# A change to a kernel

A Trainium2 kernel in raw Bass. Each change is traced through the code before it is run; then its result is given, and at the end why.

## The inputs

From the reference program:

~~~python
D_MODEL = 2048
BATCH = 1
SEQ = 512
DEPTH = 1
N_MEM = 256
MEM_HEADS = 4
MEM_HEAD_DIM = 128
MEM_WIDTH = MEM_HEADS * MEM_HEAD_DIM
MLA_HEADS = 8
QK_NOPE = 128
QK_ROPE = 64
V_HEAD = 128
Q_LORA = 512
KV_LORA = 512
ROPE_THETA = 10000.0
MAX_POS_OFFSET = 4096
Q_BLOCK = 128
MLA_WIDTH = MLA_HEADS * V_HEAD
LRU_WIDTH = 1024
LRU_BLOCKS = 8
LRU_BLOCK_DIM = LRU_WIDTH // LRU_BLOCKS
CONV_WIDTH = 4
CONV_PAD_LEFT = 2
LRU_C = 8.0
MIX_WIDTH = MLA_WIDTH + LRU_WIDTH
SPLIT_CQ = Q_LORA
SPLIT_CKV = SPLIT_CQ + KV_LORA
SPLIT_KPE = SPLIT_CKV + QK_ROPE
SPLIT_LRUX = SPLIT_KPE + LRU_WIDTH
IN_WIDTH = SPLIT_LRUX + LRU_WIDTH
PEER_HEADS = 8
N_KEYS = 128
N_EXPERTS = N_KEYS * N_KEYS
PEER_QUERY = 256
PEER_HALF = PEER_QUERY // 2
PEER_TOPK = 16
TOKEN_BLOCK = 128
DN_ALPHA = (2.0 * DEPTH) ** 0.25
DN_BETA = (8.0 * DEPTH) ** -0.25
LN_EPS = 1e-5
RMS_EPS = 1e-6
kernel_name = "hybrid_mla_rglru_peer_encoder"
~~~

The reference program's inputs, by name, type and shape:

~~~text
x: float32 [1, 512, 2048]
mem: float32 [1, 256, 2048]
positions: int32 [1, 512]
in_ln_g: float32 [2048]
in_ln_b: float32 [2048]
w_in: float32 [1, 2048, 3136]
q_norm_g: float32 [1, 512]
w_uq: float32 [1, 512, 1536]
kv_norm_g: float32 [1, 512]
w_ukv: float32 [1, 512, 2048]
conv_w: float32 [1, 4, 1024]
conv_b: float32 [1, 1024]
lru_wa: float32 [1, 2, 8, 128, 128]
lru_ba: float32 [1, 2, 1024]
lru_wx: float32 [1, 2, 8, 128, 128]
lru_bx: float32 [1, 2, 1024]
lru_lambda: float32 [1, 2, 1024]
attn_out_g: float32 [1, 1024]
lru_out_g: float32 [1, 1024]
w_out: float32 [1, 2048, 2048]
ln1_g: float32 [1, 2048]
ln1_b: float32 [1, 2048]
w_mq: float32 [1, 2048, 512]
w_mk: float32 [1, 2048, 512]
w_mv: float32 [1, 2048, 512]
w_mo: float32 [1, 512, 2048]
ln2_g: float32 [1, 2048]
ln2_b: float32 [1, 2048]
w_pq: float32 [1, 2048, 2048]
sub_keys1: float32 [1, 128, 128]
sub_keys2: float32 [1, 128, 128]
peer_u: float32 [1, 16384, 2048]
peer_v: float32 [1, 16384, 2048]
ln3_g: float32 [1, 2048]
ln3_b: float32 [1, 2048]
~~~

## The kernel

This version passes the check below. Parts that the changes do not touch are left out, as marked.

~~~python
import math
from contextlib import ExitStack
import numpy as np
import concourse.bass as bass
from concourse import mybir
F32 = mybir.dt.float32
I32 = mybir.dt.int32
U32 = mybir.dt.uint32
ALU = mybir.AluOpType
ACT = mybir.ActivationFunctionType
AX = mybir.AxisListType.X
P = 128
D = 2048
S = 512
NB = S // P
KT = D // P
MEM = 256
MH = 4
HEADS = 8
NOPE = 128
ROPE = 64
LORA = 512
LW = 1024
NL = LW // P
PH = 8
NK = 128
TOPK = 16
HK = PH * TOPK
HALVES = 2 * PH
CQ, CKV, KPE, LRUX = 512, 1024, 1088, 2112
ALPHA = 2.0 ** 0.25
LN_EPS = 1e-5
RMS_EPS = 1e-6
ATT_SCALE = (NOPE + ROPE) ** -0.5
MEM_SCALE = 128.0 ** -0.5
TW = 1024
NW = 8
BANK = 512
ARENA = 53184
C_CONVW, C_CONVB, C_BA, C_BX, C_LAM, C_QG, C_KVG, C_AG, C_LG, C_FREQ, C_SIGN = 0, 32, 40, 56, 72, 88, 92, 96, 104, 112, 113
NCOL = 114
TWO_PI_A = 6.28125
TWO_PI_B = float(np.float32(round((2 * math.pi - TWO_PI_A) * 2 ** 20) / 2 ** 20))
TWO_PI_C = float(2 * math.pi - TWO_PI_A - TWO_PI_B)
ROUND = 12582912.0
SCORE_BANKS = [4, 5, 2, 3]
QUAD = [0, 1, 2, 3]
DB = 2
DT = DB * P
# ... lines 50 to 56 stand in the diff
FIRST = [sum(TILES[:g]) for g in range(4)]
GCAP = max(TILES)
PQ_AFTER = [2, 5, 8, 11]
TURN_AFTER = 17
ONEHOT_FROM = 19
RSTEPS = 2 * HK // 4
HALVES_BEFORE = 34
ROWS_BEFORE = HALVES_BEFORE // 2 + 1
POSITIONS = sum(TILES) - TILES[0] + sum(TILES)
def half_pos(k):
    return 3 + (k - HALVES_BEFORE) * (POSITIONS - 6) // (2 * RSTEPS - HALVES_BEFORE)
ROUTE_POS = {8: 2, 15: 3}
W_UNITS = ([f"mix0.{h}.{c}" for h in range(2) for c in QUAD] + ["mix2.0", "b0.q", "mix2.1"]
           + [f"b0.wo{c}" for c in QUAD] + ["mix2.2", "b0.pq0", "mix2.3", "b0.pq1"] + [f"mix31.{c}" for c in QUAD]
           + ["b0.pq2", "d.q", "b0.pq3"] + [f"d.wo{c}" for c in QUAD] + ["b1.q", "d.pq0"]
           + [f"b1.wo{c}" for c in QUAD] + ["d.pq1", "d.pq2", "d.pq3"])
for _t in range(TILES[0]):
    W_UNITS.append(f"U0.{_t}")
    if _t in PQ_AFTER:
        W_UNITS.append(f"b1.pq{PQ_AFTER.index(_t)}")
for _g in range(4):
    W_UNITS += [f"V{_g}.{c}.{l}" for c in QUAD for l in range(TILES[_g] // ET)]
    if _g < 3:
        W_UNITS += [f"U{_g + 1}.{t}" for t in range(TILES[_g + 1])]
def weigh_pos(q):
    if q < TILES[0] // 8:
        return (0, 1, 2, 3, 5)[q]
    g = max(k for k in range(4) if FIRST[k] // 8 <= q)
    i = q - FIRST[g] // 8
    start = sum(TILES[:g]) + sum(TILES[1:g])
    return start + 12 + 8 * i if 8 * i + 8 < TILES[g] else start + TILES[g]
GATES_AFTER = {q: 2 * sum(1 for k in range(2 * RSTEPS) if half_pos(k) < weigh_pos(q - 2)) + 5 for q in range(5, NK // 8)}
def pairs_of(unit):
    if unit[:4] == "mix0":
        return 2
    return 1 if unit[0] in "UV" or ".wo" in unit else 4
W_AT, _n = {}, 0
for _u in W_UNITS:
    _n += pairs_of(_u)
    W_AT[_u] = _n
PE_STEPS = ([f"b0.x1T{q}" for q in QUAD] + ["b0.qT", "b0.sc", "b0.pT", "b0.pv"] + [f"b0.x2T{q}" for q in QUAD]
            + ["b0.pqT0", "b0.key0", "b0.pqT1", "b0.key1", "b0.pqT2", "b0.key2"]
# ... lines 99 to 139 left out
        self.eng, self.sem, self.base, self.k, self.outer = eng, sem, 0, 0, []
# ... lines 141 to 153 left out
def build(nc, x, memT, pos, cols_d, w_once, w_mix, w_row, w_feat, wq_pairs, lru_w, keysT, gains, peer_u, peer_v,
          peer_ut, peer_vt, gates_d, out):
    N_ONCE = w_once.shape[0]
    with ExitStack() as ctx:
        def sem(name):
            return ctx.enter_context(nc.semaphore(name))
# ... lines 160 to 162 left out
        def place(name, cols, at=None, dt=F32):
            at = at0[0] if at is None else at
            at0[0] = at + cols
            assert at + cols <= ARENA, (name, at + cols)
            v = arena[:, at:at + cols]
            return v if dt == F32 else v.bitcast(dt)
# ... lines 169 to 175 left out
        W2 = [W[:, s * PW:(s + 1) * PW] for s in range(SLOTS)]
        KM = place("KM", MH * MEM, 32768)
        VM = place("VM", 2 * 512, 33792)
        C = place("C", 8 * S, 34816)
        GAIN_G, GAIN_B = C[:, 0:D], C[:, D:2 * D]
        SC, SC2, MISC = 38912, 43008, 51712
        at0[0] = SC
        COS, SINS, KR = (place(n, S) for n in ("cos", "sins", "kr"))
        RS = place("rs", S)
        SQ = [place(f"sq{e}", S) for e in range(2)]
        TMP, TMP2 = place("tmp", S), place("tmp2", S)
        assert at0[0] == SC2
        LX = [place(f"lx{e}", S + 4) for e in range(2)]
        XC1 = [place(f"xc{e}", S) for e in range(2)]
        LWT = [place(f"lw{e}", 4 * P) for e in range(2)]
        R_ = [place(f"r{d}", S) for d in range(2)]
        I_ = [place(f"i{d}", S) for d in range(2)]
        D_ = [place(f"d{d}", S) for d in range(2)]
        H_ = [place(f"h{d}", S) for d in range(2)]
        at0[0] = SC2
        WQ = place("wq", 1536)
        at0[0] += 512
        QN = [place(f"qn{e}", S) for e in range(2)]
        QR = place("qr", S)
        PM = [place(f"pm{e}", S) for e in range(4)]
        PT = place("pt", 4 * S)
        VH = [place(f"vh{e}", 4 * P) for e in range(2)]
        assert at0[0] == MISC
        UB = [place("u0", D, 8192), place("u1", D, 10240), place("u2", D, SC2)]
        VB = [place("v0", D, 12288), place("v1", D, 16384), place("v2", D, SC2 + 2 * D)]
        ACC = place("acc", D, 14336)
        ACC1 = X[:, 0:D]
        XTD = place("xT dense", DB * D, 18432)
        SCR1 = place("dense scratch", 2048, 22528)
        QTD, OTD = SCR1[:, 0:1024], SCR1[:, 1024:2048]
        QF = [SCR1[:, e * 1024:(e + 1) * 1024] for e in range(2)]
        OH = [SCR1[:, e * 1024:(e + 1) * 1024] for e in range(2)]
        G = place("g", GCAP * DT, 32768)
        XT = place("xT", D, SC)
        PR, PRT = place("pr", 1024), place("prT", 1024)
        QB = [PR[:, e * 512:(e + 1) * 512] for e in range(2)]
        QT, OT = PRT[:, 0:512], PRT[:, 512:1024]
        assert at0[0] == SC2 and 32768 + GCAP * DT <= SC2
# ... lines 219 to 225 stand in the diff
        CAND = place("cand", CH * TOPK)
        EQ = CAND
        TV = place("top values", 2 * CH)
        TI = place("top index", 2 * CH, dt=U32)
        TIF = place("top index as float", 2 * CH)
        CP = place("chosen places", CH, dt=U32)
        CA = place("first part", CH, dt=U32)
        CB = place("second part", CH, dt=U32)
        CAF, CBF = place("caf", CH), place("cbf", CH)
        S1, S2 = place("s1", CH), place("s2", CH)
        CV, GATE = place("chosen sums", HK), place("gate", HK)
        IDX = place("idx", DB * HK, dt=I32)
        GATE4 = place("gates", NB * HK)
        S1D, S2D = place("first keys", DB * HK), place("second keys", DB * HK)
        assert at0[0] <= MISC
        at0[0] = MISC
        IDENT = place("ident", P)
        ONES = place("ones", P)
        IOTA = place("iota", NK)
        C4 = place("c4", 16)
        SM = place("small", 256)
        DOT = [place(f"dot{e}", 4) for e in range(2)]
        GEL = [place(f"gel{e}", 4) for e in range(2)]
        AV = [place(f"act{e}", 4) for e in range(2)]
        TB = arena[:, at0[0]:at0[0] + 3 * DT]
        assert at0[0] + 3 * DT <= ARENA
        COLS = place("cols", NCOL)
        KEYS = place("keys", 2 * NK)
        STATS, MV, RSTD, NEWTON = SM[:, 0:24], SM[:, 24:26], SM[:, 26:27], SM[:, 27:28]
        GS, GR = SM[:, 48:50], SM[:, 56:58]
        STATS3 = [SM[:, 112 + 24 * e:136 + 24 * e] for e in range(2)]
        MV3, RSTD3, NEWTON3 = SM[:, 200:204], SM[:, 204:206], SM[:, 206:208]
        LM = [SM[:, 64 + 16 * k:80 + 16 * k] for k in range(6)]
        MX, NMX, RSUM, RINV = ([SM[:, 64 + 16 * u + 4 * k:68 + 16 * u + 4 * k] for u in range(3)] for k in range(4))
        MX2 = [SM[:, 160 + 8 * e:161 + 8 * e] for e in range(4)]
        NM2 = [SM[:, 161 + 8 * e:162 + 8 * e] for e in range(4)]
        RSM2 = [SM[:, 162 + 8 * e:163 + 8 * e] for e in range(4)]
        RI2 = [SM[:, 163 + 8 * e:164 + 8 * e] for e in range(4)]
        ps = ctx.enter_context(nc.psum_tensor("ps", [P, 8, BANK], F32))
        def bank(k, n=BANK):
            return ps[:, k, 0:n]
        def two_banks(k):
            return ps[:, k:k + 2, :].rearrange("p a n -> p (a n)")
        def col(k):
            return COLS[:, k:k + 1]
        def feature(kt):
            return Y4[:, :, bass.ds(kt, 1), :].rearrange("p b a t -> p b (a t)")
        def by_block(v):
            return v.rearrange("p (b t) -> p b t", b=NB)
        def xrow(b):
            return X[:, b * D:(b + 1) * D]
        consts_set = sem("consts_set")
        consts2_set = sem("consts2_set")
        cols_in = sem("cols_in")
        keys_in = sem("keys_in")
        x_in = [sem(f"x_in{b}") for b in range(NB)]
        mem_in = [sem(f"mem_in{e}") for e in range(2)]
        pos_in = sem("pos_in")
        gain0_in, gain1_in, gain2_in, gain3_in = (sem(f"gain{k}_in") for k in range(4))
        w_full = [sem(f"w_full{s}") for s in range(NW)]
        w_used = sem("w_used")
        mem_ev = sem("mem_ev")
        ln0_done = sem("ln0_done")
        x0T_mm, x0T_ev = sem("x0T_mm"), sem("x0T_ev")
        lw_full = [sem(f"lw_full{e}") for e in range(2)]
        r_mm = sem("r_mm")
        xbank_free, gbank_free, rbank_free = sem("xbank_free"), sem("gbank_free"), sem("rbank_free")
        conv_done, lru_done, u_ready = sem("conv_done"), sem("lru_done"), sem("u_ready")
        tanh_done, lam_abs, lam_exp = sem("tanh_done"), sem("lam_abs"), sem("lam_exp")
        angle, rope_tab = sem("angle"), sem("rope_tab")
        l2_ev = sem("l2_ev")
        rms_sq, rms_added, rms_sum = sem("rms_sq"), sem("rms_added"), sem("rms_sum")
        rms_mm, rms_done = sem("rms_mm"), sem("rms_done")
        kr_done = sem("kr_done")
        kv_ev = sem("kv_ev")
        wq_full = sem("wq_full")
        qpe_mm, qn_mm, qn_ev, qr_done = sem("qpe_mm"), sem("qn_mm"), sem("qn_ev"), sem("qr_done")
        s_mm, nmx_done, exp_done, p_done = sem("s_mm"), sem("nmx_done"), sem("exp_done"), sem("p_done")
        t_mm, pt_ev, pv_mm, o_ev, vh_done = sem("t_mm"), sem("pt_ev"), sem("pv_mm"), sem("o_ev"), sem("vh_done")
        wb_full = [sem(f"wb_full{s}") for s in range(SLOTS)]
        wb_used = sem("wb_used")
        steps_mm, steps_ev, steps_dv = sem("steps_mm"), sem("steps_ev"), sem("steps_dv")
        u_full = [sem(f"u_full{e}") for e in range(3)]
        v_full = [sem(f"v_full{e}") for e in range(3)]
        u_free, v_free = sem("u_free"), sem("v_free")
        gel_done, act_done = sem("gel_done"), sem("act_done")
# ... lines 312 to 318 stand in the diff
        y_ready, y_out = sem("y_ready"), sem("y_out")
        pool_tick = sem("pool_tick")
        dve_done, dve_tick, act_tick = sem("dve_done"), sem("dve_tick"), sem("act_tick")
        block = ctx.enter_context(nc.Block())
        @block.sync
        def _(sp):
            half = KT * MEM // 2
            sp.dma_start(MEMT[:, 0:half], memT[:, 0:half]).then_inc(mem_in[0], 16)
            sp.dma_start(W[:, 0:TW], w_once[0]).then_inc(w_full[0], 16)
            sp.dma_start(MEMT[:, half:2 * half], memT[:, half:2 * half]).then_inc(mem_in[1], 16)
            sp.dma_start(COLS, cols_d).then_inc(cols_in, 16)
            for s in range(1, NW):
                sp.dma_start(W[:, s * TW:(s + 1) * TW], w_once[s]).then_inc(w_full[s], 16)
            def load_x(b):
                sp.dma_start(X[:, b * D:(b + 1) * D], x[b * P:(b + 1) * P, :]).then_inc(x_in[b], 16)
            load_x(0)
            sp.dma_start(GAIN_G, gains[0:1, :].partition_broadcast(P)).then_inc(gain0_in, 16)
            sp.dma_start(GAIN_B, gains[1:2, :].partition_broadcast(P)).then_inc(gain0_in, 16)
            for s in range(NW):
                sp.wait_ge(w_used, s + 1)
                sp.dma_start(W[:, s * TW:(s + 1) * TW], w_once[NW + s]).then_inc(w_full[s], 16)
                if s < 3:
                    load_x(s + 1)
            sp.dma_start(KEYS, keysT).then_inc(keys_in, 16)
            sp.dma_start(TMP.bitcast(I32), pos.partition_broadcast(P)).then_inc(pos_in, 16)
            with sp.Fori(2, N_ONCE // NW) as i:
                for s in range(NW):
                    sp.wait_ge(w_used, i * NW + (s - NW + 1))
                    sp.dma_start(W[:, s * TW:(s + 1) * TW],
                                 w_once[bass.ds(i * NW + s, 1), :, :].rearrange("t p n -> p (t n)")
                                 ).then_inc(w_full[s], 16)
            done = N_ONCE // NW * NW
            for t in range(done, N_ONCE):
                sp.wait_ge(w_used, t - NW + 1)
                sp.dma_start(W[:, (t - done) * TW:(t - done + 1) * TW], w_once[t]).then_inc(w_full[t - done], 16)
            at = [0]
            def pair(src, unit):
                n = at[0]
                s = (n + 1) % SLOTS
                if n < SLOTS:
                    sp.wait_ge(w_used, N_ONCE - 2 * SLOTS + 2 + 2 * n)
                else:
                    sp.wait_ge(wb_used, n - SLOTS + 1)
                sp.dma_start(W2[s], src).then_inc(wb_full[s], 16)
                at[0] += 1
                assert at[0] <= W_AT[unit] and at[0] > W_AT[unit] - pairs_of(unit), (unit, at)
            def pairs(src, first, count, unit):
                for k in range(first, first + count):
                    pair(src[k], unit)
            MQ, MO, PQ = 0, 4, 8
            for h in range(2):
                for c in QUAD:
                    pairs(w_mix, 4 * c + 2 * h, 2, f"mix0.{h}.{c}")
            pairs(w_mix, 0, 4, "mix2.0")
            pairs(w_row, MQ, 4, "b0.q")
            pairs(w_mix, 4, 4, "mix2.1")
            for c in QUAD:
                pairs(w_row, MO + c, 1, f"b0.wo{c}")
            pairs(w_mix, 8, 4, "mix2.2")
            pairs(w_row, PQ, 4, "b0.pq0")
            pairs(w_mix, 12, 4, "mix2.3")
            pairs(w_row, PQ + 4, 4, "b0.pq1")
            for c in QUAD:
                pairs(w_mix, 4 * c, 4, f"mix31.{c}")
            pairs(w_row, PQ + 8, 4, "b0.pq2")
            pairs(w_feat, 0, 4, "d.q")
            pairs(w_row, PQ + 12, 4, "b0.pq3")
            for c in QUAD:
                pairs(w_row, MO + c, 1, f"d.wo{c}")
            pairs(w_row, MQ, 4, "b1.q")
            pairs(w_feat, 4, 4, "d.pq0")
            for c in QUAD:
                pairs(w_row, MO + c, 1, f"b1.wo{c}")
            for c in (1, 2, 3):
                pairs(w_feat, 4 + 4 * c, 4, f"d.pq{c}")
            def load_gates(q):
                if q >= 2:
                    sp.wait_ge(g_ready, q - 1)
                sp.dma_start(WD[q % 2].rearrange("p (g n) -> p g n", g=DT // TG),
# ... lines 398 to 411 stand in the diff
                    load_gates(2)
                if p == TILES[0] + 4:
                    load_gates(3)
                if p == TILES[0] + 6:
                    load_gates(4)
                start = 0
                for g in range(4):
                    if p == start + 2 * TILES[g] + SLOTS and g == 2:
                        sp.wait_ge(wb_used, W_AT[f"V2.3.{TILES[2] // ET - 1}"])
                        sp.dma_start(GAIN3_G, gains[6:7, :].partition_broadcast(P)).then_inc(gain3_in, 16)
                        sp.dma_start(GAIN3_B, gains[7:8, :].partition_broadcast(P)).then_inc(gain3_in, 16)
                    start += 2 * TILES[g]
            p = 0
            for g in range(4):
                for t in range(TILES[g]):
                    pair(peer_ut[FIRST[g] + t], f"U{g}.{t}")
                    if g == 0 and t in PQ_AFTER:
                        c = PQ_AFTER.index(t)
                        pairs(w_row, PQ + 4 * c, 4, f"b1.pq{c}")
                    beside(p)
                    p += 1
                for c in QUAD:
                    for l in range(TILES[g] // ET):
                        pair(peer_vt[(FIRST[g] // ET + l) * 4 + c], f"V{g}.{c}.{l}")
                        beside(p)
                        p += 1
            sp.wait_ge(y_ready, 1)
            sp.dma_start(out[0:P, :], ACC).then_inc(y_out, 16)
            sp.wait_ge(y_ready, 2)
            sp.dma_start(out[P:2 * P, :], ACC1).then_inc(y_out, 16)
            for b in (2, 3):
                for half in range(2):
                    sp.wait_ge(y_ready, 2 * b + half - 1)
                    cols = slice(half * D // 2, (half + 1) * D // 2)
                    sp.dma_start(out[b * P:(b + 1) * P, cols], xrow(b)[:, cols]).then_inc(y_out, 16)
            sp.wait_ge(y_out, 16 * 6)
        @block.gpsimd
        def _(pool):
            pool.memset(IDENT, 0.0).then_inc(consts_set, 1)
            pool.memset(ONES, 1.0).then_inc(consts_set, 1)
            for e in range(2):
                pool.memset(LX[e], 0.0).then_inc(consts_set, 1)
            pool.iota(IOTA, pattern=[[1, NK]], base=0, channel_multiplier=0,
                      allow_small_or_imprecise_dtypes=True).then_inc(consts_set, 1)
            pool.wait_ge(consts_set, 5)
            pool.affine_select(out=IDENT, in_=IDENT, compare_op=ALU.not_equal, fill=1.0, base=0,
                               pattern=[[-1, P]], channel_multiplier=1).then_inc(consts2_set, 1)
            for n in range(NL):
                if n >= 2:
                    pool.wait_ge(r_mm, n - 1)
                pool.dma_start(LWT[n % 2], lru_w[n]).then_inc(lw_full[n % 2], 16)
            pool.wait_ge(lru_done, NL + 1)
            pool.dma_start(WQ, wq_pairs[0]).then_inc(wq_full, 16)
            pool.wait_ge(kv_ev, 16)
            def copy_v(hp):
                for e in range(2):
                    pool.wait_ge(pv_mm, hp * 2 + (e + 1))
                    pool.sem_inc(pool_tick, 1)
                    pool.tensor_copy(VH[e].rearrange("p (t v) -> p t v", t=4),
                                     V.rearrange("p (t w) -> p t w", t=4)[:, :, bass.ds(hp * 256 + e * P, P)]
                                     ).then_inc(vh_done, 1)
            with pool.Fori(0, HEADS // 2 - 1) as hp:
                copy_v(hp)
                pool.wait_ge(qn_mm, hp * 2 + 2)
                pool.sem_inc(pool_tick, 1)
                pool.dma_start(WQ, wq_pairs[bass.ds(hp + 1, 1), :, :].rearrange("a p n -> p (a n)")
                               ).then_inc(wq_full, 16)
            copy_v(HEADS // 2 - 1)
            pool.wait_ge(qn_mm, HEADS)
            pool.dma_start(GAIN_G, gains[4:5, :].partition_broadcast(P)).then_inc(gain2_in, 16)
            pool.dma_start(GAIN_B, gains[5:6, :].partition_broadcast(P)).then_inc(gain2_in, 16)
            pool.wait_ge(pv_mm, HEADS + 2)
            pool.dma_start(GAIN1_G, gains[2:3, :].partition_broadcast(P)).then_inc(gain1_in, 16)
            pool.dma_start(GAIN1_B, gains[3:4, :].partition_broadcast(P)).then_inc(gain1_in, 16)
            def load_gates(q):
                pool.wait_ge(g_ready, q - 1)
                pool.dma_start(WD[q % 2].rearrange("p (g n) -> p g n", g=DT // TG),
                               gates_d[:, :, q * 8 * TG:(q + 1) * 8 * TG].rearrange("g p n -> p g n")
                               ).then_inc(wd_in_late[q % 2], 16)
            def u_row(r):
                e, before = U_TURNS[r]
                if r % 32 == 0:
                    pool.wait_ge(idx_ready, r // 32 + 1)
# ... lines 495 to 501 stand in the diff
                e, before = V_TURNS[r]
                if before is not None:
                    pool.wait_ge(v_free, before + 1)
                elif e == 1:
                    pool.wait_ge(wb_used, W_AT["mix0.1.3"])
                elif e == 2:
                    pool.wait_ge(sk_free, 16)
                pool.indirect_dma_start(VB[e], None, peer_v, bass.IndirectOffsetOnAxis(ap=IDX[:, r:r + 1], axis=0)
                                        ).then_inc(v_full[e], 16)
            for s in range(4):
                u_row(s)
            for j in range(RSTEPS):
                for s in range(4):
                    if j + 1 < RSTEPS:
                        u_row(4 * j + 4 + s)
                    v_row(4 * j + s)
                    for q in range(5, NK // 8):
                        if GATES_AFTER[q] == 4 * j + s:
                            load_gates(q)
        @block.tensor
        def _(pe):
            def tile_wait(t, ahead=0):
                pe.wait_ge(w_full[t % NW], ahead * (16 // NW) + 16 * (t // NW + 1))
            def tile(t):
                return W[:, (t % NW) * TW:(t % NW + 1) * TW]
            pe.sem_inc(t_mm, 4)
            pe.sem_inc(pv_mm, 2)
            t = 0
            for h in range(MH):
                for half in range(2):
                    tile_wait(t)
                    if h == 0:
                        pe.wait_ge(mem_in[half], 16)
                    for k in range(8):
                        kt = half * 8 + k
                        last = pe.matmul(bank(h, MEM), tile(t)[:, k * P:(k + 1) * P], MEMT[:, kt * MEM:(kt + 1) * MEM],
                                         start=(kt == 0), stop=(kt == KT - 1))
                    last.then_inc(w_used, 1)
                    t += 1
            for j in range(8):
                tile_wait(t)
# ... lines 543 to 563 left out
            def from_x0(out_ap, t, ahead):
                for half in range(2):
                    tile_wait(t + half, ahead)
                    for k in range(8):
                        kt = half * 8 + k
                        last = pe.matmul(out_ap, tile(t + half)[:, k * P:(k + 1) * P], A[:, kt * S:(kt + 1) * S],
# ... lines 570 to 618 left out
            for half in range(2):
                if half:
# ... lines 621 to 686 left out
            def wpair():
                n = at[0]
                pe.wait_ge(wb_full[(n + 1) % SLOTS], 16 * (n // SLOTS + 1))
                return W2[(n + 1) % SLOTS]
# ... lines 691 to 759 left out
            def b_keys(b, c):
                evicted(f"b{b}.pqT{c}")
                for k in range(4):
                    last = pe.matmul(ps[:, 7, k * P:(k + 1) * P], QT[:, k * P:(k + 1) * P],
                                     KEYS[:, (k % 2) * NK:(k % 2 + 1) * NK], start=True, stop=True)
# ... lines 765 to 774 left out
            def d_features(k, unit):
                for f in range(4):
                    w = wpair()
                    for kt in range(KT):
                        last = pe.matmul(ps[:, k + f // 2, (f % 2) * DT:(f % 2 + 1) * DT], w[:, kt * P:(kt + 1) * P],
                                         XTD[:, kt * DT:(kt + 1) * DT], start=(kt == 0), stop=(kt == KT - 1))
                    used(last, unit)
            def d_queries():
# ... lines 783 to 786 left out
                for tb in range(DB):
                    for h in range(MH):
                        last = pe.matmul(ps[:, 2 * tb + h // 2, (h % 2) * MEM:(h % 2 + 1) * MEM],
                                         QTD[:, h * DT + tb * P:h * DT + (tb + 1) * P], KM[:, h * MEM:(h + 1) * MEM],
                                         start=True, stop=True)
                    did(last, f"d.sc{tb}")
            def d_memory():
# ... lines 794 to 800 left out
                for h in range(MH):
                    for m in range(2):
                        last = pe.matmul(ps[:, 4 + h // 2, (h % 2) * DT:(h % 2 + 1) * DT],
                                         VM[:, m * 512 + h * P:m * 512 + (h + 1) * P],
                                         DPRT[:, (2 * h + m) * DT:(2 * h + m + 1) * DT], start=(m == 0), stop=(m == 1))
                did(last, "d.pv")
                evicted("d.pv")
                for c in QUAD:
                    w = wpair()
                    for tb in range(DB):
                        if c >= 2:
                            told(f"d.wo{c - 2}.{tb}")
                        for kt in range(4):
                            last = pe.matmul(bank((c % 2) * 2 + tb), OTD[:, kt * DT + tb * P:kt * DT + (tb + 1) * P],
# ... lines 815 to 820 left out
            def d_keys(c):
                evicted(f"d.pq{c}")
                for tb in range(DB):
                    for f in range(4):
                        last = pe.matmul(ps[:, 4 + (c % 2) * 2 + tb, f * P:(f + 1) * P],
                                         QF[c % 2][:, f * DT + tb * P:f * DT + (tb + 1) * P],
                                         KEYS[:, (f % 2) * NK:(f % 2 + 1) * NK], start=True, stop=True)
# ... lines 828 to 861 left out
            evicted("b0.key3")
            b_queries(1)
            d_turned("x2T", ["d.x2_0", "d.x2_1"])
            d_pq(0)
            d_keys(0)
            evicted("d.key0.1")
            b_memory(1)
            d_pq(1)
            told("b1.wo3")
            d_keys(1)
            d_pq(2)
            d_keys(2)
            evicted("d.key2.1")
            b_x2(1)
            d_pq(3)
            evicted("b1.x2T3")
            d_keys(3)
            def u_tile(g, t, between=None):
                e = FIRST[g] + t
                if e % 2 == 0 and e >= 8:
                    pe.wait_ge(gl_done, e // 2 - 3)
                w = wpair()
                for kt in range(KT):
                    if kt == KT // 2 and between is not None:
                        one_hots(between, 2)
                    last = pe.matmul(ps[:, (e // 2) % 4, (e % 2) * DT:(e % 2 + 1) * DT], w[:, kt * P:(kt + 1) * P],
                                     XTD[:, kt * DT:(kt + 1) * DT], start=(kt == 0), stop=(kt == KT - 1))
                used(last, f"U{g}.{t}")
            def one_hots(first, count):
                for n in range(first, first + count):
                    pe.wait_ge(hots_ready, n + 1)
                    if n < 4:
                        pe.wait_ge(tb_ev, 1)
                    else:
                        pe.wait_ge(ws_ev, n - 3)
                    for i in range(4):
                        last = pe.matmul(ps[:, 4 + n % 4, i * NK:(i + 1) * NK], OH[n % 2][:, (4 + i) * NK:(5 + i) * NK],
                                         OH[n % 2][:, i * NK:(i + 1) * NK], start=True, stop=True)
                    last.then_inc(oh_mm, 1)
            def v_quad(g, c, l):
                if c == 0 and l % 2 == 0:
                    pe.wait_ge(g_ready, FIRST[g] // 8 + l // 2 + 1)
# ... lines 904 to 910 stand in the diff
                        t = 4 * l + i
                        last = pe.matmul(bank(4 + (c % 2) * 2 + tb), G[:, t * DT + tb * P:t * DT + (tb + 1) * P],
                                         w[:, i * 512:(i + 1) * 512], start=(t == 0), stop=(t == TILES[g] - 1))
                used(last, f"V{g}.{c}.{l}")
            for t in range(TILES[0]):
                if ONEHOT_FROM <= t < ONEHOT_FROM + DT // 16:
                    n = 4 * (t - ONEHOT_FROM)
                    one_hots(n, 2)
                    u_tile(0, t, n + 2)
                else:
                    u_tile(0, t)
                if t in PQ_AFTER:
                    b_pq(1, PQ_AFTER.index(t))
                if t - 1 in PQ_AFTER:
                    b_pq_turned(1, PQ_AFTER.index(t - 1))
                if t - 2 in PQ_AFTER:
                    b_keys(1, PQ_AFTER.index(t - 2))
                if t == TURN_AFTER:
                    pe.wait_ge(gated, 12)
                    evicted("b1.key3")
                    for n in range(3 * DB):
                        src = (S1D, S2D, GATE4[:, 2 * HK:4 * HK])[n // DB]
                        last = pe.transpose(ps[:, 4 + n // 4, (n % 4) * P:(n % 4 + 1) * P],
                                            src[:, (n % DB) * HK:(n % DB + 1) * HK], IDENT)
                    last.then_inc(tb_mm, 1)
            for g in range(4):
                for c in QUAD:
                    for l in range(TILES[g] // ET):
                        v_quad(g, c, l)
                if g < 3:
                    for t in range(TILES[g + 1]):
                        u_tile(g + 1, t)
            assert order == PE_STEPS and at[0] == W_AT[W_UNITS[-1]]
        @block.scalar
        def _(act):
            def tick():
                act.sem_inc(act_tick, 1)
            def evict(dst, src):
                return act.activation(dst, src, ACT.Copy)
            act.sem_inc(xbank_free, 2)
            act.sem_inc(gbank_free, 2)
            act.sem_inc(rbank_free, 1)
# ... lines 953 to 957 left out
            for h in range(MH):
                act.wait_ge(w_used, 2 * (h + 1))
                evict(KM[:, h * MEM:(h + 1) * MEM], bank(h, MEM)).then_inc(mem_ev, 1)
            act.wait_ge(w_used, 16)
            for m in range(2):
                evict(VM[:, m * 512:(m + 1) * 512], bank(4 + m)).then_inc(mem_ev, 1)
            for n in range(4 * NB):
                b, q = n // 4, n % 4
                act.wait_ge(x0T_mm, n + 1)
                evict(A.rearrange("p (k s) -> p k s", k=KT)[:, 4 * q:4 * q + 4, b * P:(b + 1) * P],
# ... lines 968 to 972 left out
            with act.Fori(0, NL // 2) as i:
                for e in range(2):
                    act.wait_ge(w_used, i * 8 + (16 + 2 * e + 2))
                    act.wait_ge(conv_done, i * 2 + (e + 1))
                    evict(LX[e][:, 2:2 + S], bank(e)).then_inc(xbank_free, 1)
# ... lines 978 to 1007 left out
            for j in range(8):
                act.wait_ge(w_used, 48 + 2 * j + 2)
                evict(C[:, j * S:(j + 1) * S], bank(j)).then_inc(l2_ev, 1)
# ... lines 1011 to 1018 left out
            for hh in range(HEADS // 2):
                act.wait_ge(w_used, 66 + hh + 1)
                for h in (2 * hh, 2 * hh + 1):
                    evict(KN[:, h * S:(h + 1) * S], bank(4 + h % 4)).then_inc(kv_ev, 1)
            for half in range(2):
                act.wait_ge(w_used, 70 + 2 * half + 2)
                for b in range(NB):
                    evict(V[:, b * 1024 + half * 512:b * 1024 + (half + 1) * 512], bank(b)).then_inc(kv_ev, 1)
            with act.Fori(0, HEADS // 2) as hp:
                for e in range(2):
                    act.wait_ge(qn_mm, hp * 2 + (e + 1))
                    evict(QN[e], bank(e)).then_inc(qn_ev, 1)
# ... lines 1031 to 1035 left out
                def turned(n):
# ... lines 1037 to 1040 left out
                    evict(PT.rearrange("p (k s) -> p k s", k=4)[:, :, qb * P:(qb + 1) * P],
                          bank(6 + n % 2).rearrange("p (k s) -> p k s", k=4)).then_inc(pt_ev, 1)
                def output(e):
                    act.wait_ge(pv_mm, hp * 2 + (e + 3))
                    tick()
                    evict(feature(hp * 2 + e), by_block(bank(e))).then_inc(o_ev, 1)
# ... lines 1047 to 1067 left out
            def turned(b, name):
                for q in QUAD:
                    product(f"b{b}.{name}{q}")
                    did(evict(XT[:, q * 512:(q + 1) * 512], bank(4 + q)), f"b{b}.{name}{q}")
            def queries(b):
                turned(b, "x1T")
                product(f"b{b}.q")
                did(evict(QB[0], bank(4)), f"b{b}.q")
                product(f"b{b}.qT")
                did(evict(QT, bank(5)), f"b{b}.qT")
# ... lines 1078 to 1084 left out
            def memory(b):
                product(f"b{b}.pT")
                did(evict(PRT, two_banks(4)), f"b{b}.pT")
                product(f"b{b}.pv")
                did(evict(OT, bank(6)), f"b{b}.pv")
            def pq(b, c):
                product(f"b{b}.pq{c}")
                did(evict(QB[c % 2], bank(4 + c % 2)), f"b{b}.pq{c}")
            def pq_turned(b, c):
                product(f"b{b}.pqT{c}")
                did(evict(QT, bank(6)), f"b{b}.pqT{c}")
            def to_ring(n, k, name):
                product(name)
                if n >= 4:
                    act.wait_ge(sk_free, n - 3)
                did(evict(SK[n % 4], bank(k)), name)
            def keys(b, c):
                to_ring(c if b == 0 else 12 + c, 7, f"b{b}.key{c}")
            def d_turned(name):
                for g in range(8):
                    product(f"d.{name}{g}")
                    did(evict(XTD.rearrange("p (k t) -> p k t", k=KT)[:, 4 * (g % 4):4 * (g % 4) + 4, (g // 4) * P:(g // 4 + 1) * P],
                              bank(g % 4).rearrange("p (k t) -> p k t", k=4)), f"d.{name}{g}")
            def d_pq(c):
                product(f"d.pq{c}")
                did(evict(QF[c % 2], two_banks((c % 2) * 2)), f"d.pq{c}")
            def d_keys(c, tb):
                to_ring(4 + 2 * c + tb, 4 + (c % 2) * 2 + tb, f"d.key{c}.{tb}")
            def gate_exps(n):
                c = (n - 4) // 2 if 4 <= n < 12 else n % 4
                act.wait_ge(top_done, n + 1)
                act.activation(GATE[:, c * CH:(c + 1) * CH], GATE[:, c * CH:(c + 1) * CH], ACT.Exp).then_inc(gate_exp, 1)
            steps = [0]
            def gelu_rows():
                j = steps[0]
                steps[0] += 1
                act.wait_ge(u_free, 4 * j + 4)
                if j >= 2:
                    act.wait_ge(act_done, j - 1)
                act.activation(GEL[j % 2], DOT[j % 2], ACT.Gelu).then_inc(gel_done, 1)
                if j == RSTEPS // 2:
# ... lines 1126 to 1135 stand in the diff
                e = FIRST[g] + t
                act.activation(G[:, t * DT:(t + 2) * DT], bank((e // 2) % 4), ACT.Gelu).then_inc(gl_done, 1)
            queries(0)
            exps("b0.max", PR, 6, 0, "b0.exp")
            memory(0)
            turned(0, "x2T")
            pq(0, 0)
            pq_turned(0, 0)
            keys(0, 0)
            act.activation(ACC, xrow(0), ACT.Copy, scale=ALPHA).then_inc(acc_ready, 1)
            pq(0, 1)
            pq_turned(0, 1)
            keys(0, 1)
            gate_exps(0)
            gelu_rows()
            gate_exps(1)
            gelu_rows()
            gelu_rows()
            gelu_rows()
            pq(0, 2)
            pq_turned(0, 2)
            keys(0, 2)
            d_turned("x1T")
            product("d.q")
            did(evict(QTD, two_banks(4)), "d.q")
            gate_exps(2)
            for tb in range(DB):
                exps(f"d.max{tb}", DPR[:, tb * 1024:(tb + 1) * 1024], 2 * tb, 1 + tb, f"d.exp{tb}")
            pq(0, 3)
            pq_turned(0, 3)
            keys(0, 3)
            gelu_rows()
            for tb in range(DB):
                product(f"d.pT{tb}")
                did(evict(DPRT.rearrange("p (n t) -> p n t", n=8)[:, :, tb * P:(tb + 1) * P],
                          two_banks(2 * tb).rearrange("p (n t) -> p n t", n=8)), f"d.pT{tb}")
            product("d.pv")
            did(evict(OTD, two_banks(4)), "d.pv")
            queries(1)
            d_turned("x2T")
            gate_exps(3)
# ... lines 1177 to 1198 left out
            for t in range(0, ONEHOT_FROM - 3, 2):
# ... lines 1200 to 1231 left out
            evict(TB, turn[:, 0:3 * DT]).then_inc(tb_ev, 1)
            t = ONEHOT_FROM // 2 * 2 - 2
            for n in range(DT // 4):
# ... lines 1235 to 1266 left out
        def _(dve):
# ... lines 1268 to 1322 left out
            with dve.Fori(0, NL // 2) as i:
# ... lines 1324 to 1336 left out
                for e in range(2):
# ... lines 1338 to 1357 left out
                    gate = feature(i * 2 + (8 + e))
                    dve.tensor_tensor(gate, gate, by_block(H_[0]), ALU.mult).then_inc(lru_done, 1)
                link.leave(NL // 2)
            def swapped(src):
                half = ROPE // 2
                for k in range(4):
                    to, frm = k * half, (k ^ 1) * half
                    last = dve.tensor_tensor(TMP[to:to + half, :], src[frm:frm + half, :], SINS[to:to + half, :], ALU.mult)
# ... lines 1366 to 1435 left out
            def top16(src, width, vals, idxs, count):
                for half in range(2):
                    def at(t, n):
                        return t[:, n * TOPK + half * 8:n * TOPK + half * 8 + 8]
# ... lines 1440 to 1445 left out
                    if half == 0:
# ... lines 1447 to 1454 left out
            def best_keys(n, keys_there):
                dve.wait_ge(steps_ev, ACT_AT[keys_there])
                tick()
                top16(SK[n % 4], NK, TV, TI, 2 * HC)
# ... lines 1459 to 1461 left out
            def best_pairs(b, c):
# ... lines 1463 to 1476 left out
                for half, place_f in ((0, CAF), (1, CBF)):
                    link(dve.tensor_tensor(four(EQ), place_f.rearrange("p (h k) -> p h k", k=TOPK).unsqueeze(3)
                                           .broadcast_to(shape), iota, ALU.is_equal))
                    link(dve.tensor_tensor(four(EQ), four(EQ), tif[:, :, half, :].unsqueeze(2).broadcast_to(shape),
                                           ALU.mult))
                    link(dve.tensor_reduce(numbers[half], EQ.rearrange("p (n a) -> p n a", a=TOPK), AX, ALU.add))
                if b < 2:
                    dve.scalar_tensor_tensor(out=IDX[:, here], in0=S1, scalar=float(NK), in1=S2, op0=ALU.mult,
                                             op1=ALU.add).then_inc(idx_ready, 1)
            def gates(n, b, c):
                dve.wait_ge(gate_exp, n + 1)
                gate = GATE[:, c * CH:(c + 1) * CH].rearrange("p (h k) -> p h k", k=TOPK)
                link(dve.tensor_reduce(GS, gate, AX, ALU.add))
                link(dve.reciprocal(GR, GS))
                dve.tensor_tensor(GATE4[:, b * HK + c * CH:b * HK + (c + 1) * CH].rearrange("p (h k) -> p h k", k=TOPK),
                                  gate, GR.unsqueeze(2).broadcast_to([P, HC, TOPK]), ALU.mult).then_inc(gated, 1)
# ... lines 1493 to 1529 left out
            def one_hot_vectors(n):
# ... lines 1531 to 1535 left out
                link(dve.tensor_tensor(oh, IOTA.unsqueeze(1).unsqueeze(1).broadcast_to([P, 2, 4, NK]),
                                       turn[:, 0:2, here].unsqueeze(3).broadcast_to([P, 2, 4, NK]), ALU.is_equal))
                dve.tensor_tensor(oh[:, 0], oh[:, 0], turn[:, 2, here].unsqueeze(2).broadcast_to([P, 4, NK]), ALU.mult
                                  ).then_inc(hots_ready, 1)
            def weigh(q, i):
# ... lines 1541 to 1545 left out
                g = G[:, i * 8 * DT:(i + 1) * 8 * DT].rearrange("p (e g t) -> p e g t", e=8, t=TG)
                dve.tensor_tensor(g, g, WD[q % 2].rearrange("p (g e t) -> p e g t", e=8, t=TG), ALU.mult
# ... lines 1548 to 1636 left out
            for n in range(DT // 4):
# ... lines 1638 to 1703 left out
            for tb in range(DB):
# ... lines 1705 to 1707 left out
                for half in range(2):
                    cols = slice(half * D // 2, (half + 1) * D // 2)
# ... lines 1710 to 1712 left out
def kernel(**a):
# ... lines 1714 to 1741 left out
    once += [tiles(v_cols[:, half * 512:(half + 1) * 512]) for half in range(2)]
# ... lines 1743 to 1776 left out
    gates_d = nc.dram_tensor("dense_gates", (DT // TG, P, NK * TG), F32, kind="Internal").ap()
    build(nc, *args, gates_d, out)
    r = run(nc, [arrays], core_ids=[0])
    return r.results[0]["y"].reshape(1, S, D)
~~~

## The check

Each version is built for the chip and then run in the instruction-level simulator with its race detector on. The run must end, and the outputs must be finite and agree with the reference within bounds. A version can fail by a data race, a semaphore race, a deadlock, NaN or inf, wrong values, a read of memory that it has not written, or a refusal by the build. The simulator fills memory that was never written with NaN and refuses most reads of bytes that still belong to an earlier tile.

## Change 1, to the kernel above

~~~diff
--- before.py
+++ after.py
@@ -50,7 +50,7 @@
 ET = 4
 CH = 2 * TOPK
 HC = 2
-TG = 32
+TG = 16
 PW = 2 * TW
 SLOTS = 4
 TILES = [40, 32, 32, 24]
@@ -219,7 +219,7 @@
         GAIN1_G, GAIN1_B = place("gain1 g", D, SC2), place("gain1 b", D)
         GAIN3_G, GAIN3_B = place("gain3 g", D, SC), place("gain3 b", D)
         DPR, DPRT = place("dense probs", 2048, SC2), place("dense probs T", 2048)
-        WS = place("gate staging", NK * TG, SC2)
+        WS = [place(f"gate staging {e}", NK * TG, SC2 + e * NK * TG) for e in range(2)]
         WD = [SCR1, place("gates of tiles", 2048, SC2 + D)]
         SKR = place("key scores", 4 * 512)
         SK = [SKR[:, e * 512:(e + 1) * 512] for e in range(4)]
@@ -312,7 +312,7 @@
         sk_free, idx_ready, top_done, gate_exp, gated = (sem(n) for n in ("sk_free", "idx_ready", "top_done", "gate_exp", "gated"))
         tb_mm, tb_ev = sem("tb_mm"), sem("tb_ev")
         hots_ready, oh_mm = sem("hots_ready"), sem("oh_mm")
-        ws_ev, gates_out = sem("ws_ev"), sem("gates_out")
+        ws_ev, gates_out = sem("ws_ev"), [sem(f"gates_out{e}") for e in range(2)]
         wd_in = [sem(f"wd_in{e}") for e in range(2)]
         wd_in_late = [sem(f"wd_in_late{e}") for e in range(2)]
         gl_done, g_ready, x_added, acc_ready = sem("gl_done"), sem("g_ready"), sem("x_added"), sem("acc_ready")
@@ -398,14 +398,15 @@
                              gates_d[:, :, q * 8 * TG:(q + 1) * 8 * TG].rearrange("g p n -> p g n")
                              ).then_inc(wd_in[q % 2], 16)
             def store_gates(k):
-                sp.wait_ge(ws_ev, 8 * k + 8)
-                sp.dma_start(gates_d[k], WS).then_inc(gates_out, 16)
+                sp.wait_ge(ws_ev, 4 * k + 4)
+                sp.dma_start(gates_d[k], WS[k % 2]).then_inc(gates_out[k % 2], 16)
             def beside(p):
                 for k in range(DT // TG):
-                    if p == ONEHOT_FROM + 2 * k + SLOTS:
+                    if p == ONEHOT_FROM + k + SLOTS:
                         store_gates(k)
                         if k == DT // TG - 1:
-                            sp.wait_ge(gates_out, 16 * (DT // TG))
+                            for e in range(2):
+                                sp.wait_ge(gates_out[e], 8 * (DT // TG))
                             load_gates(0)
                             load_gates(1)
                 if p == TILES[0] + 3:
@@ -495,7 +496,8 @@
                 if before is not None:
                     pool.wait_ge(u_free, before + 1)
                 elif e == 2:
-                    pool.wait_ge(gates_out, 16 * (DT // TG))
+                    for half in range(2):
+                        pool.wait_ge(gates_out[half], 8 * (DT // TG))
                 pool.indirect_dma_start(UB[e], None, peer_u, bass.IndirectOffsetOnAxis(ap=IDX[:, r:r + 1], axis=0)
                                         ).then_inc(u_full[e], 16)
             def v_row(r):
@@ -904,7 +906,7 @@
                 w = wpair()
                 for tb in range(DB):
                     if l == 0 and g * 4 + c < 2:
-                        pe.wait_ge(ws_ev, 8 * (DT // TG))
+                        pe.wait_ge(ws_ev, DT // 4)
                     elif l == 0:
                         pe.wait_ge(x_added, 2 * (g * 4 + c - 2) + tb + 1)
                     for i in range(4):
@@ -1126,10 +1128,10 @@
                     act.activation(ACC1, xrow(1), ACT.Copy, scale=ALPHA).then_inc(acc_ready, 1)
             def stage_gates(n):
                 act.wait_ge(oh_mm, n + 1)
-                i = n % 8
-                if i == 0 and n:
-                    act.wait_ge(gates_out, 2 * n)
-                evict(WS.rearrange("p (a t) -> p a t", t=TG)[:, :, 4 * i:4 * i + 4],
+                k, i = n // 4, n % 4
+                if i == 0 and k >= 2:
+                    act.wait_ge(gates_out[k % 2], 16 * (k // 2))
+                evict(WS[k % 2].rearrange("p (a t) -> p a t", t=TG)[:, :, 4 * i:4 * i + 4],
                       bank(4 + n % 4).rearrange("p (t a) -> p a t", t=4)).then_inc(ws_ev, 1)
             def gelu_dense(g, t):
                 act.wait_ge(wb_used, W_AT[f"U{g}.{t + 1}"])
~~~

### Trace

1. Hunks in order.
 - `TG = 32` becomes 16, so `DT // TG` goes from 8 to 16. It touches `load_gates`, `weigh`, `beside` and `gates_d`.
 - `WS` becomes two buffers of NK*TG = 2048 columns, at SC2 and SC2+2048.
 - `gates_out` becomes two semaphores.
 - `store_gates(k)` waits `ws_ev` 4k+4 and stores `WS[k % 2]`. `beside` fires at p = 23+k, and the last store waits on both semaphores.
 - Pool `u_row`, for slot 2, waits on both semaphores.
 - `v_quad` waits `ws_ev` at DT//4.
 - `stage_gates` uses k = n//4, i = n%4 and waits for the store two groups back.

2. Space and shapes. `WS[0]` covers SC2..SC2+2048 and `WS[1]` SC2+2048..SC2+4096, the same 4096 columns as before. The following `place("gates of tiles", 2048, SC2 + D)` resets the cursor to SC2+4096, so later names do not move. `gates_d` is (16, 128, 2048). `store_gates` moves [128, 2048] to [128, 2048]. In `load_gates`, WD is split as g=16 by n=128, and the source slice is 8*TG = 128 wide, so the shapes match. For q = 15 the slice ends at 2048, the row end. One semaphore is added: the printed list comes to about 108, below the 256 on the core, of which some are reserved.

3. Are the values laid out the same? Step n holds tokens 4n..4n+3. The new write goes to group n//4 at `4 * i`: n=0 gives group 0, columns 0..3; n=31 gives group 7, columns 12..15, tokens 124..127; n=63 gives group 15, columns 12..15, tokens 252..255. Each group's buffer is filled by i = 0..3 across all a, so no byte is stored unwritten. `weigh` views G as (e g t) with t=16 and g=16, product 256 = DT. It views WD as (g e t): 16*8*16 = 2048. Token g*16+t and expert e agree on both sides. The operand stays at partition plus three dims.

4. May ACT overwrite a buffer still being stored? `if i == 0 and k >= 2: act.wait_ge(gates_out[k % 2], 16 * (k // 2))`. k=2 waits `gates_out[0]` 16, which is store 0. k=3 waits `gates_out[1]` 16, store 1. k=9 waits `gates_out[1]` 64, stores 1, 3, 5, 7. k=15 waits 112, seven odd stores through 13. Each is exactly the store that last read the buffer. Groups 0 and 1 have no predecessor in WS.

5. Can two stores share a semaphore in flight, so that the count mixes partial increments? The DMA page of the Trainium skill warns of this: a shared count can be met before the earlier transfer lands. Store k+2 needs `ws_ev` 4(k+2)+4, and ACT reaches that only after `gates_out[k % 2]` shows store k complete. So one store per semaphore is in flight at a time. Stores k and k+1 may overlap, but on different semaphores, source buffers and DRAM rows. The split of the semaphore is what keeps the counts unambiguous.

6. The last tenants of SC2..SC2+4096 before `WS` are `DPR`, `DPRT` and the gain-1 rows. Is the first new write less ordered? The old n=0 already wrote stripes over all 128 a, spanning all 4096 columns. The new n=0 touches only the first half, and `WS[1]` is first written at n=4, later on the same queue. The order that served the old first write covers both.

7. Later tenants. `WD[1]` lies exactly on `WS[1]`, `UB[2]` on `WS[0]`, and `WD[0]` is `SCR1`, which holds OH. At k=15, p=38, SP waits `ws_ev` 64, then `gates_out[e]` >= 8*16 = 128 for both. Each semaphore gets eight stores of 16 = 128, so the waits are reachable and mean all stores have landed. `load_gates(0)` thus reads complete DRAM; OH is free because ACT's 64th eviction followed `oh_mm` 64. Pool waits for both at 128 before filling `UB[2]`; on one semaphore alone it could miss a store, but the loop takes both.

8. Could SP, PE and ACT block each other? U0 has 40 tiles, and p = 23..38 all fall inside it. `pair` for p=23+k waits for the use of the unit four before, U0.(19+k); all `b1.pq` units end by tile 11. Tile 19+k issues one-hots 4k..4k+3, so `ws_ev` 4k+4 needs nothing beyond that tile on PE.
 - First: PE tile 21 issues n=8..11, waiting `ws_ev` up to 8. Tile 22, n=12, waits `ws_ev` 9, hence stage 8, hence store 0 at p=23, whose slot was freed by tile 19 and whose `ws_ev` 4 is met.
 - Middle: stage 32 (k=8) waits for store 6 at p=29, freed by tile 25, with `ws_ev` 28 met; PE is at tile 27.
 - Last: stage 60 (k=15) waits for store 13 at p=36, freed by tile 32. PE at tile 34 has its pair already issued.
 No cycle in the printed waits.

9. ACT's interleaving of `gelu_dense` with `stage_gates` is left out. Does the new cadence demand more from it? The old store m stood at p=23+2m and needed stage 8m+7. Now p=23+2m needs only stage 8m+3, and stage 8m+7 is asked for at p=24+2m. So SP is asked for each stage no earlier. ACT's wait at n=8m is on store 2m-2 at p=21+2m, the place of the old store m-1. The new wait at n=8m+4 is on store 2m-1 at p=22+2m, needing tile 18+2m used, while the one-hots awaited come from tile 20+2m. Tile 18+2m needs gelus only through tile 11+2m, and the printed start of ACT's loop sets t to 16. This closes too.

10. `v_quad` waits `ws_ev` DT//4 = 64, the old 8*8, so banks 4..7 are free of staging reads. One-hot n rewrites bank 4+n%4 after `ws_ev` n-3, the reading of n-4; this is unchanged.

11. DMA rules. A gate load now has 16 runs of 512 bytes per partition. With 128 partitions over 16 engines that is 128 data descriptors per engine and side, far below the SP limit of 65,535. 512 bytes is also the line-rate minimum the DMA page gives. Pool's late loads have the same shape, modest beside the 16 KiB carveout.

12. Left-out lines in DVE and ACT could name `gates_out` or carry an old count. No printed line names the old single `gates_out` or carries an old count, and `weigh` and `load_gates` derive from TG. The riskiest new access is ACT's write into `WS[k % 2]` while the other buffer is being stored; `act.wait_ge(gates_out[k % 2], 16 * (k // 2))` closes it, with the 128 waits closing the reuse by `WD[1]` and `UB[2]`. No fault was found, so the forecast is a pass.

Verdict before the run: it passes the check (chance of passing: 91 in 100).

### Result

The version passed the check. It also gave the right result on a Trainium2 chip.

## Why change 1 passed

A near version failed with a semaphore race:

~~~text
SemaphoreRace: Activation (I-9720) waits for semaphore $192 gates_out >= 16, which can be met by SP (I-465) (incremented it to 16) and also by SP (I-469) (incremented it to 32): on hardware the wait may pass after either.
~~~

From that version to this one:

~~~diff
--- before.py
+++ after.py
@@ -313,5 +313,5 @@
         tb_mm, tb_ev = sem("tb_mm"), sem("tb_ev")
         hots_ready, oh_mm = sem("hots_ready"), sem("oh_mm")
-        ws_ev, gates_out = sem("ws_ev"), sem("gates_out")
+        ws_ev, gates_out = sem("ws_ev"), [sem(f"gates_out{e}") for e in range(2)]
         wd_in = [sem(f"wd_in{e}") for e in range(2)]
         wd_in_late = [sem(f"wd_in_late{e}") for e in range(2)]
@@ -400,5 +400,5 @@
             def store_gates(k):
                 sp.wait_ge(ws_ev, 4 * k + 4)
-                sp.dma_start(gates_d[k], WS[k % 2]).then_inc(gates_out, 16)
+                sp.dma_start(gates_d[k], WS[k % 2]).then_inc(gates_out[k % 2], 16)
             def beside(p):
                 for k in range(DT // TG):
@@ -406,5 +406,6 @@
                         store_gates(k)
                         if k == DT // TG - 1:
-                            sp.wait_ge(gates_out, 16 * (DT // TG))
+                            for e in range(2):
+                                sp.wait_ge(gates_out[e], 8 * (DT // TG))
                             load_gates(0)
                             load_gates(1)
@@ -496,5 +497,6 @@
                     pool.wait_ge(u_free, before + 1)
                 elif e == 2:
-                    pool.wait_ge(gates_out, 16 * (DT // TG))
+                    for half in range(2):
+                        pool.wait_ge(gates_out[half], 8 * (DT // TG))
                 pool.indirect_dma_start(UB[e], None, peer_u, bass.IndirectOffsetOnAxis(ap=IDX[:, r:r + 1], axis=0)
                                         ).then_inc(u_full[e], 16)
@@ -1129,5 +1131,5 @@
                 k, i = n // 4, n % 4
                 if i == 0 and k >= 2:
-                    act.wait_ge(gates_out, 16 * (k - 1))
+                    act.wait_ge(gates_out[k % 2], 16 * (k // 2))
                 evict(WS[k % 2].rearrange("p (a t) -> p a t", t=TG)[:, :, 4 * i:4 * i + 4],
                       bank(4 + n % 4).rearrange("p (t a) -> p a t", t=4)).then_inc(ws_ev, 1)
~~~

The place most easily broken is ACT's wait before it refills a staging buffer. `WS` is now two halves, and store 1 needs only `ws_ev` 8, which ACT reaches without waiting for any store. Stores 0 and 1 can therefore be in flight together.

The near version counted both on one `gates_out`. ACT waited for `16 * (k - 1)`, which is 16 at k = 2. The message names that wait (I-9720) and two SP increments that can meet it: I-465, to 16, and I-469, to 32. They are likely stores 0 and 1. The DMA page gives the reason: each of up to 16 engines posts its own +1, so two transfers in flight on one semaphore can fill the count before the first has landed. ACT could then overwrite `WS[0]` while store 0 still reads it; that harm on a chip was not run.

In this version `then_inc(gates_out[k % 2], 16)` gives each buffer its own semaphore, and `act.wait_ge(gates_out[k % 2], 16 * (k // 2))` counts only stores of that buffer. Store k+2 needs `ws_ev` 4k+12, which ACT reaches only after that wait has seen store k complete, so each semaphore has one store in flight. The rule comes from the message and the DMA page.

The trace in hindsight. Step 5 decided it: it asked whether two stores can share a count and found that stores k and k+1 overlap but use different semaphores, which is what the near version lacked. Step 4's counts recompute: 16 at k = 2 and k = 3, 64 at k = 9, 112 at k = 15. So do step 8's places: stores 0, 6 and 13 at p = 23, 29 and 36.

Step 9 and step 12 rested on left-out ACT and DVE lines and said so. The pass settles for the simulator that those lines add no deadlock and no stale count. The chip run separately gave the right result.

To carry over. When one staging buffer becomes two and a refill waits for one DMA store while the other's may still be in flight, check that each buffer's stores increment a semaphore of their own. Check too that the refill wait counts only that buffer's stores, since a shared count can be met by the other store's increments.
